# A change to a kernel

A Trainium2 kernel in raw Bass. Each change is traced through the code before it is run; then its result is given, and at the end why.

## The inputs

From the reference program:

~~~python
D_MODEL = 1024
BATCH = 1
SEQ = 256
DEPTH = 2
N_A_LAYERS = DEPTH // 2
N_B_LAYERS = DEPTH - N_A_LAYERS
D_SSM = D_MODEL
SSM_GROUP = 16
N_GROUPS = D_SSM // SSM_GROUP
STATE = 64
N_HEADS = 16
HEAD_DIM = 64
D_ATT = N_HEADS * HEAD_DIM
D_FF = 2816
CONV_W = 3
Q_BLOCK = 128
EPS = 1e-6
DT_MIN = 1e-3
DT_MAX = 1e-1
N_HEADS_A = 16
N_KV_A = 4
HEAD_DIM_A = 64
WINDOW = 128
N_HEADS_B = 8
KEY_DIM_B = 128
VAL_DIM_B = 128
CONV_K = 4
CHUNK = 64
NUM_BUCKETS = 32
MAX_DISTANCE = 128
DN_ALPHA = (2 * DEPTH) ** 0.25
DN_BETA = (8 * DEPTH) ** -0.25
LN_EPS = 1e-5
NORM_EPS = 1e-6
NEG_INF = -1e30
Q_A = N_HEADS_A * HEAD_DIM_A
KV_W = N_KV_A * HEAD_DIM_A
QK_B = N_HEADS_B * KEY_DIM_B
V_B = N_HEADS_B * VAL_DIM_B
CONV_CH = 2 * QK_B + V_B
SPLIT_SIZES = (Q_A, KV_W, KV_W, CONV_CH, N_HEADS_B, N_HEADS_B, V_B, 2 * D_MODEL)
N_IN = sum(SPLIT_SIZES)
SPLIT_POINTS = tuple(int(s) for s in np.cumsum(SPLIT_SIZES)[:-1])
_drawn_inputs = setup_inputs
def setup_inputs(seed=0):
    out = dict(first_inputs(seed))
    for name, value in second_inputs(seed + 1).items():
        if name != "x":
            out[name + "_2"] = value
    return out
def setup_inputs(seed=0):
    import zlib
    import numpy as np
    out = dict(_drawn_inputs(seed))
    spreads = {}
    factors = {'norm_mix': 5.139,
     'norm_ffn': 2.668,
     'norm_kv': 5.112,
     'norm_final': 2.723,
     'ssm_a_re': 8.0,
     'ssm_b_re': 3.231,
     'ssm_b_im': 3.204,
     'ssm_c_re': 3.255,
     'ssm_c_im': 3.207,
     'ffn_conv_b': 7.917,
     'dn_norm_g_2': 6.942,
     'sinks_2': 8.0,
     'rel_bias_2': 3.131}
    for name, (base, spread) in spreads.items():
        noise = np.random.default_rng([zlib.crc32(name.encode()), seed]).standard_normal(out[name].shape)
        drawn = base * np.exp(spread * noise) if base else spread * noise
        out[name] = __import__('jax').numpy.asarray(drawn.astype(out[name].dtype))
    for name, factor in factors.items():
        out[name] = (out[name] * factor).astype(out[name].dtype)
    return out
~~~

## The kernel

This version passes the check below. Parts that the changes do not touch are left out, as marked.

~~~python
import math
from contextlib import ExitStack
import numpy as np
import concourse.bass as bass
from concourse import mybir
F32 = mybir.dt.float32
F32R = mybir.dt.float32r
ALU = mybir.AluOpType
ACT = mybir.ActivationFunctionType
AX_X = mybir.AxisListType.X
P = 128
SEQ = 256
D = 1024
KT = D // P
TT = SEQ // P
D_FF = 2816
FT = D_FF // P
DEPTH = 2
EPS = 1e-6
# ... lines 20 to 23 left out
GROUPS, GH, ST = 64, 16, 64
PAIRS = GROUPS // 2
Q = 4
NC_ = SEQ // Q
A1, A4_, F0, A8_, A16, A32, POWERS = 0, 3, 4, 8, 9, 10, 11
RING = 4
HEADS, HD = 16, 64
# ... lines 31 to 39 left out
PK, PN = 4, 512
RAW, SPL = 2, 3
TRP = 4
# ... lines 43 to 97 left out
def plan():
    panels, gemms = [], {}
# ... lines 100 to 107 left out
        gemms[name] = cols
# ... lines 109 to 143 left out
def build(nc, T, out):
    panels, gemms = plan()
    n_panels = len(panels)
    es = ExitStack()
    with es:
        def sb(name, shape, dt=F32, stack=es):
            return stack.enter_context(nc.sbuf_tensor(name, shape, dt))
        sems = {}
        def sem(name):
            if name not in sems:
                sems[name] = es.enter_context(nc.semaphore(name))
            return sems[name]
# ... lines 156 to 161 stand in the diff
        cst = sb("cst", [P, N_CONST])
        cols = sb("cols", [P, 6, 104])
        bdw_hi = sb("bdw_hi", [P, DEPTH, KT, 16], F32R)
# ... lines 165 to 175 left out
        xT_hi, xT_lo = xT[:, :, 0, :], xT[:, :, 1, :]
        gb = sb("gb", [P, 2, D])
        tb = sb("tb", [P, 2, SEQ])
        s1 = ExitStack()
        uT = sb("uT", [P, KT, SEQ], F32, s1)
        Bm = sb("Bm", [P, 2, PAIRS, Q, 32], F32, s1)
        bu = sb("bu", [P, 2, PAIRS, NC_], F32, s1)
        CT = sb("CT", [P, 2, PAIRS, GH], F32, s1)
        Kbd = sb("Kbd", [P, 2, Q, P], F32, s1)
        tmpv = sb("tmpv", [P, 2, 1024], F32, s1)
        Dsel = sb("Dsel", [P, 8, GH], F32, s1)
        s1c = ExitStack()
# ... lines 188 to 193 stand in the diff
        s1a.close()
        s1b = ExitStack()
        CAm = sb("CAm", [P, RING, Q, 2, 4, 32], F32, s1b)
        s1b.close()
# ... lines 198 to 204 stand in the diff
        bdw = bu_flat[:, 1024:1024 + DEPTH * KT * 16].rearrange("p (i k n) -> p i k n", i=DEPTH, n=16)
# ... lines 206 to 211 stand in the diff
        u_lags = xn_flat.rearrange("p (k n) -> p k n", n=NC_)
        V1 = xn_flat.rearrange("p (k q r c) -> p r k q c", q=4, r=2, c=8)
# ... lines 214 to 220 left out
        hbuf = sb("hbuf", [P, 2, 2, SEQ], F32, s2)
# ... lines 222 to 278 left out
        acc = [es.enter_context(nc.psum_tensor(f"acc{i}", [P, 1024], F32)) for i in range(2)]
        turn_banks = [es.enter_context(nc.psum_tensor(f"trp{i}", [P, 1024], F32)) for i in range(2)]
        trp = [turn_banks[i // 2][:, 512 * (i % 2):512 * (i % 2) + 512] for i in range(TRP)]
        ftab_d = nc.dram_tensor("ftab_d", (HEADS, P, P), F32, kind="Internal").ap()
        raw_loaded = [sem(f"raw_loaded{i}") for i in range(RAW)]
        hi_ready, lo_ready, panel_used = sem("hi_ready"), sem("lo_ready"), sem("panel_used")
        acc_ready = sem("acc_ready")
        acc_freed = [sem("acc_freed0"), sem("acc_freed1")]
        use, filled = {}, {}
        n_use = n_fill = 0
        def uses(name, count, gemm=None):
            nonlocal n_use, n_fill
            use[name] = n_use
            for j in range(count):
                if gemm:
                    filled[n_use] = (panel_used, gemms[gemm][j][-1] + 1)
                else:
                    n_fill += 1
                    filled[n_use] = (acc_ready, n_fill)
                n_use += 1
# ... lines 299 to 313 left out
            return pairs_at[name, j] if (name, j) in pairs_at else use[name] + j
        uses("par", 1)
# ... lines 316 to 322 stand in the diff
        n_use += 2
        gemm_uses("glu")
        up_uses("up0"), gemm_uses("down0")
# ... lines 326 to 364 left out
        def y_tiles(f, n=1):
            return A4(use["y"] + f // 4)[:, f % 4:f % 4 + n]
        def wait_filled(eng, u):
            eng.wait_ge(*filled[u])
        def freed(u):
            return acc_freed[u % 2], 1
        tsplits = {}
# ... lines 372 to 377 left out
        for i in range(DEPTH):
            for name in ["ln0", "delta", "mixed", "ln1"] + ["ln2"] * (i < DEPTH - 1):
                tsplit_no(f"{name}_{i}")
        norms = {n: i for i, n in enumerate(
# ... lines 382 to 388 stand in the diff
            if name.startswith("ln"):
                j, i = int(name[2]), int(name[4])
                at = (i * 3 + j) * 8
                return c0[:, 48 + at:48 + at + 8], c1[:, at:at + 8]
            at = {"mix0": 0, "mix1": 8, "ffn0": 16, "ffn1": 24, "kv": 32, "final": 96}[name]
            return c0[:, at:at + 8], None
# ... lines 395 to 405 left out
        def A4(u, f=4):
            return acc[u % 2][:, :].rearrange("p (n t) -> p n t", n=f)
# ... lines 408 to 418 left out
        def A2(u):
            return acc[u % 2][:, :].rearrange("p (t n) -> p t n", t=2)
# ... lines 421 to 441 left out
        def wait_evacuated(eng, u):
            eng.wait_ge(acc_freed[u % 2], u // 2 + 1)
# ... lines 444 to 449 left out
        def _(sp):
# ... lines 451 to 457 stand in the diff
            def output_map():
                for r, name in enumerate(("ssm_c_re", "ssm_c_im")):
                    for dup in range(2):
                        sp.dma_start(c_n[:, r, :, dup, :], T[name][0].rearrange("(f q) h p -> (q h) f p", q=8)).then_inc(sem("ssm_c_in"), 16)
                sp.dma_start(cst[:, C_PAIR:], T["const_masks"][:, C_PAIR:]).then_inc(sem("masks_in"), 16)
            def parameters():
                sp.dma_start(bdw[:, :, :, :], T["w_in_2"][:, :, 4608:4624].rearrange("i (k p) n -> p i k n", p=P)).then_inc(sem("bdw_in"), 16)
                sp.dma_start(row[:, :, 0, :], T["a_log_2"].partition_broadcast(P)).then_inc(sem("misc_in"), 16)
                sp.dma_start(row[:, :, 1, :], T["dt_bias_2"].partition_broadcast(P)).then_inc(sem("misc_in"), 16)
                sp.dma_start(snk[:, :, :], T["sinks_2"].partition_broadcast(P)).then_inc(sem("misc_in"), 16)
                sp.dma_start(dng[:, :, :], T["dn_norm_g_2"].partition_broadcast(P)).then_inc(sem("misc_in"), 16)
            for p, (w, index, k0, kt, (c0, c1)) in enumerate(panels):
# ... lines 470 to 477 left out
                if p == 4:
                    output_map()
# ... lines 480 to 487 stand in the diff
                slot, half = raw[:, p % RAW, 0:kt, :], PN // 2
                if c1 == c0 + half:
                    sp.dma_start(slot, src[:, :, c0:c0 + PN]).then_inc(raw_loaded[p % RAW], 32)
                else:
                    sp.dma_start(slot[:, :, 0:half], src[:, :, c0:c0 + half]).then_inc(raw_loaded[p % RAW], 16)
                    sp.dma_start(slot[:, :, half:PN], src[:, :, c1:c1 + half]).then_inc(raw_loaded[p % RAW], 16)
            for t in range(TT):
                sp.wait_ge(sem("out_ready"), t + 1)
                sp.dma_start(out[0, t * P:t * P + P, :], x[:, t, :]).then_inc(sem("out_stored"), 16)
            sp.wait_ge(sem("out_stored"), 16 * TT)
        @block.gpsimd
        def _(pool):
            step = Steps(pool, "pool_steps")
            tt = nc.gpsimd.tensor_tensor
            ts = nc.gpsimd.tensor_scalar
            def do(ins):
                step(ins)
                step.settle()
# ... lines 506 to 569 left out
        def _(act):
# ... lines 571 to 580 left out
            def split_hi(p):
                if p >= n_panels:
                    return
                act.wait_ge(raw_loaded[p % RAW], 32 * (p // RAW + 1))
                if p >= SPL:
                    act.wait_ge(panel_used, p - SPL + 1)
                kt = panels[p][3]
                A(w_hi[:, p % SPL, 0:kt, :], raw[:, p % RAW, 0:kt, :], ACT.Copy).then_inc(hi_ready, 1)
# ... lines 589 to 597 left out
            def tsplit(name, gain=None, bias=None, groups=range(4), to=xT):
# ... lines 599 to 601 left out
                    act.wait_ge(sem("turned"), n + 1)
                    tr = trp[n % TRP][:, :].rearrange("p (k t) -> p k t", k=2)
                    if gain is None:
                        A(to_hi[:, 2 * g:2 * g + 2, :], tr, ACT.Copy).then_inc(sem("xhi_ready"), 2)
# ... lines 606 to 612 left out
                        ins.then_inc(sem("xhi_ready"), 1)
            def ffn(f):
# ... lines 615 to 636 left out
                def hidden(j, u):
# ... lines 638 to 641 left out
                    A(hT_hi[:, 2 * j:2 * j + 2, :], hbuf[:, (f * 11 + j) % 2], ACT.Copy).then_inc(sem("hhi_ready"), 1)
                gemm(f"up{f}", gate, hidden)
                gemm(f"down{f}", lambda j, u: None)
            u = use["par"]
            wait_filled(act, u)
            step(A(par[:, 0:2, :], acc[u % 2][:, 0:2 * PAIRS].rearrange("p (q k) -> p q k", q=2), ACT.Copy))
# ... lines 648 to 655 stand in the diff
                n = sum(q[1] for q in parts)
                ins = A(cols[:, i, 0:n], acc[u % 2][:, i * P:i * P + n], ACT.Copy)
                if i < 5:
                    step(ins)
# ... lines 660 to 672 stand in the diff
                    A(uT[:, 4 * j:4 * j + 4, :], A4(u), ACT.Copy).then_inc(*freed(u))
                return evacuate
            def token_lags(half, ks):
                fs = slice(4 * half, 4 * half + 4)
                for k in ks:
                    for lag in range(Q):
                        to = u_lags[32 * lag:32 * lag + 32, 16 * half + k:16 * half + 16:4, :].rearrange("p f (q c) -> p f q c", c=8)
# ... lines 680 to 699 stand in the diff
            A(ftab, acc[u % 2][0:HEADS, 0:P], ACT.Copy).then_inc(*freed(u))
            wait_evacuated(act, u)
# ... lines 702 to 708 stand in the diff
                if f >= RING:
                    act.wait_ge(sem("bu_filled"), f - RING + 1)
                A(BT[:, f % RING].rearrange("p k r m -> p (k r m)"), acc[u % 2][:, :], ACT.Copy).then_inc(*freed(u))
            def driven(f):
                act.wait_ge(sem("bu_filled"), f + 1)
                if f == 4:
                    act.wait_ge(sem("Bm_ready"), 4)
                    act.wait_ge(sem("bdw_ready"), 1)
                A(bu[:, :, 4 * f:4 * f + 4, :], trp[1 + f % 3][:, :].rearrange("p (k r c) -> p r k c", k=4, r=2), ACT.Copy).then_inc(sem("bu_copied"), 1)
# ... lines 718 to 738 stand in the diff
                    A(Kbd[:, :, :, g * GH:g * GH + GH], lags[:, 2 * h:2 * h + 2], ACT.Copy, scale=const(C_PAIR + g, 1)).then_inc(sem("Kbd_ready"), 1)
            def cam(f):
                if f >= RING:
                    act.wait_ge(sem("across_done"), 4 * (f - RING + 1))
# ... lines 743 to 774 stand in the diff
            tsplit("ffn0", *gain_of("ffn0"))
            ffn(0)
            tsplit("mix1", *gain_of("mix1"), to=qx)
            def queries(j, u):
                wait_filled(act, u)
                A(qT[:, 4 * j:4 * j + 4, :], A4(u), ACT.Copy, scale=HD ** -0.5).then_inc(*freed(u))
# ... lines 781 to 988 left out
        def _(dve):
            step = Steps(dve, "dve_steps")
            V_ = nc.vector
            def do(ins):
                step(ins)
                step.settle()
            def split_lo(p):
                if p >= n_panels:
                    return
                dve.wait_ge(hi_ready, p + 1)
                kt = panels[p][3]
                V_.tensor_tensor(w_lo[:, p % SPL, 0:kt, :], raw[:, p % RAW, 0:kt, :], w_hi[:, p % SPL, 0:kt, :].bitcast(F32),
                                 ALU.subtract).then_inc(lo_ready, 1)
# ... lines 1002 to 1018 left out
            def statistics(c, t0=0, t1=TT):
                for t in range(t0, t1):
                    step(V_.bn_stats(stat[:, t, c, :], x[:, t, c * PN:c * PN + PN]))
            def moments(t, eps, center):
                one = slice(t, t + 1)
                step.settle()
                do(V_.bn_aggr(mv[:, t, :], stat[:, t].rearrange("p c s -> p (c s)")))
                if center:
                    V_.tensor_scalar(nrm[:, 0, one], mv[:, t, 1:2], eps, None, ALU.add).then_inc(sem("var_ready"), 1)
                else:
                    do(V_.tensor_tensor(nrm[:, 2, one], mv[:, t, 0:1], mv[:, t, 0:1], ALU.mult))
                    V_.scalar_tensor_tensor(nrm[:, 0, one], nrm[:, 2, one], eps, mv[:, t, 1:2], ALU.add, ALU.add).then_inc(sem("var_ready"), 1)
            def norm(name, center=False, ts=range(TT)):
                for t in ts:
                    dve.wait_ge(sem("root_ready"), TT * norms[name] + t + 1)
                    for c in (slice(0, D),) if t == 0 else (slice(0, PN), slice(PN, D)):
                        if center:
                            ins = V_.tensor_scalar(xn[:, t, c], x[:, t, c], mv[:, t, 0:1], nrm[:, 3, t:t + 1], ALU.subtract, ALU.mult)
                        else:
                            ins = V_.tensor_scalar(xn[:, t, c], x[:, t, c], nrm[:, 3, t:t + 1], None, ALU.mult)
                        ins.then_inc(sem("xn_ready"), 1)
# ... lines 1040 to 1047 left out
            def tsplit(name, gain=None, bias=None, groups=range(4), to=xT):
                to_hi, to_lo = to[:, :, 0, :], to[:, :, 1, :]
                for g in groups:
                    n = 4 * tsplits[name] + g
                    dve.wait_ge(sem("xhi_ready"), 2 * n + 2)
                    tr = trp[n % TRP][:, :].rearrange("p (k t) -> p k t", k=2)
                    ks = slice(2 * g, 2 * g + 2)
                    if gain is None:
                        V_.tensor_tensor(to_lo[:, ks, :], tr, to_hi[:, ks, :].bitcast(F32), ALU.subtract).then_inc(sem("xlo_ready"), 2)
# ... lines 1057 to 1068 left out
                                                ALU.mult, ALU.subtract).then_inc(sem("xlo_ready"), 1)
            def add_to_x(name, to, eps, center=False, scale=None, nat=None):
                def add(u, j, ts):
                    xs = x[:, ts, j * PN:j * PN + PN]
# ... lines 1073 to 1084 left out
                    dve.wait_ge(sem("first_tokens"), residuals[name] + 1)
# ... lines 1086 to 1098 left out
            def turned(name, to=xT):
# ... lines 1100 to 1103 left out
            def ffn(f, to, eps, center=False, scale=None, nat=None):
# ... lines 1105 to 1134 left out
                def hidden(j, u):
# ... lines 1136 to 1138 left out
                    V_.tensor_tensor(hT_lo[:, ts_, :], hbuf[:, hn % 2], hT_hi[:, ts_, :].bitcast(F32), ALU.subtract).then_inc(sem("hlo_ready"), 1)
                gemm(f"up{f}", gate, hidden)
                gemm(f"down{f}", add_to_x(f"down{f}", to, eps, center, scale, nat), hold=2)
            tt, ts, stt = V_.tensor_tensor, V_.tensor_scalar, V_.scalar_tensor_tensor
# ... lines 1143 to 1148 stand in the diff
            dve.sem_inc(sem("mag_in"), 1)
            do(ts(pr(6), pr(4), 1 / TWO_PI, MAGIC, ALU.mult, ALU.add))
            do(ts(pr(6), pr(6), -MAGIC, None, ALU.add))
            for part in two_pi_parts():
                do(stt(pr(4), pr(6), -part, pr(4), ALU.mult, ALU.add))
            do(ts(pr(4), pr(4), 3.1415925, -3.1415925, ALU.min, ALU.max))
            dve.sem_inc(sem("angle_ready"), 1)
# ... lines 1156 to 1167 stand in the diff
            def powers(to, of, n, by):
                t1, t2 = (tmpv[:, i, 0:n * 2 * PAIRS].rearrange("p (n r k) -> p n r k", n=n, r=2) for i in range(2))
# ... lines 1170 to 1174 left out
            dve.wait_ge(sem("trig_ready"), 3)
# ... lines 1176 to 1185 left out
            step(tt(pr(4), pr(4), pr(7), ALU.add))
            do(tt(pr(8), pr(8), pr(2), ALU.subtract))
# ... lines 1188 to 1200 stand in the diff
            def input_rows(g):
                ks = slice(8 * g, 8 * g + 8)
                for r in range(2):
                    step(tt(deep[0][:, r], bc(b_n[:, r, ks], 1, Q), bc(W[:, F0:F0 + Q, 0, ks], 3, GH), ALU.mult))
                for r in range(2):
                    step(tt(deep[1][:, r], bc(b_n[:, 1 - r, ks], 1, Q), bc(W[:, F0:F0 + Q, 1 + r, ks], 3, GH), ALU.mult))
                step.settle()
                for r in range(2):
                    for a in range(2):
                        rows = slice(a * ST, a * ST + ST)
                        step(tt(Bm[rows, r, ks, :, a * GH:a * GH + GH].rearrange("p k l h -> p l k h"), deep[0][rows, r], deep[1][rows, r], ALU.add))
# ... lines 1212 to 1238 stand in the diff
                q = c // 8
                for r in range(2 if q > 1 else 1):
# ... lines 1241 to 1249 left out
                do(tt(to, t1, t2, ALU.add))
            for g in range(4):
# ... lines 1252 to 1259 stand in the diff
            wait_filled(dve, use["BT"] + 7)
            step(V_.memset(E[:, :, :, 0, 0], 0.0))
# ... lines 1262 to 1271 left out
            advance(E[:, :, :, 2::4], E[:, :, :, 0::4], V1[:, :, :, 0::2], A8_)
            for g in range(4):
# ... lines 1274 to 1297 stand in the diff
            def diagonal(t, hs):
                return t[:, hs, :].rearrange("p h (b q) -> p h b q", b=3)[:, :, 0::2, :]
            def scores(i):
                v, hs = spot_heads(f"z{i}"), slice(2 * i, 2 * i + 2)
                dve.wait_ge(*spot_filled(f"z{i}"))
                step(V_.tensor_tensor(diagonal(zS, hs), v.rearrange("p h (b q) -> p h b q", b=3)[:, :, 0::2, :],
                                      bc(bc(const(C_NEGL), 1, 2), 1, 2), ALU.add))
                step.settle()
                V_.tensor_copy(zS[:, hs, P:2 * P], v[:, :, P:2 * P]).then_inc(spot_freed(f"z{i}")[0], 1)
# ... lines 1307 to 1310 left out
            def remainders(i):
                dve.wait_ge(*spot_filled(f"rem{i}"))
                hs = slice(2 * i, 2 * i + 2)
                V_.tensor_tensor(zS[:, hs, :], zS[:, hs, :], spot_heads(f"rem{i}"), ALU.subtract).then_inc(spot_freed(f"rem{i}")[0], 1)
            gemm("q", lambda j, u: None if j else tsplit("kv", *gain_of("kv")))
            gemm("k", lambda j, u: None, hold=1)
# ... lines 1317 to 1327 stand in the diff
            split_lo(gemms["v1"][0][0] + SPL)
            for i in range(4):
# ... lines 1330 to 1333 left out
            for j in range(2):
                u = use["oT"] + j
                dve.wait_ge(sem("ohi_ready"), j + 1)
                V_.tensor_tensor(xT_lo[:, 4 * j:4 * j + 4, :], A4(u), xT_hi[:, 4 * j:4 * j + 4, :].bitcast(F32), ALU.subtract).then_inc(*freed(u))
# ... lines 1338 to 1342 left out
            for i in range(DEPTH):
# ... lines 1344 to 1380 left out
                def scores(n):
# ... lines 1382 to 1467 left out
                def low_part(h):
                    dve.wait_ge(sem("ahi_ready"), 2 * i + h + 1)
                    hs = slice(4 * h, 4 * h + 4)
                    V_.tensor_tensor(xT_lo[:, hs, :], qaT[:, hs, :], xT_hi[:, hs, :].bitcast(F32), ALU.subtract).then_inc(sem("alo_ready"), 1)
# ... lines 1472 to 1474 left out
                def decayed(t, half):
# ... lines 1476 to 1481 left out
                    V_.scalar_tensor_tensor(AT[:, t, hs], v[:, :, 0], DK ** -0.5, AT[:, t, hs], ALU.mult, ALU.mult).then_inc(*freed(u))
# ... lines 1483 to 1492 stand in the diff
                for t in range(TT):
# ... lines 1494 to 1498 left out
                for t in range(TT):
                    u = use[f"Z{i}_0_{t}"]
                    wait_filled(dve, u)
                    V_.tensor_tensor(UT[:, t], bc(bc(const(C_SID, BL), 1, DH), 1, 2), Z2(u), ALU.subtract).then_inc(*freed(u))
# ... lines 1503 to 1605 left out
        def _(pe):
            mm = nc.tensor.matmul
            def claim(u):
                if u >= 2:
                    pe.wait_ge(acc_freed[u % 2], u // 2)
                return acc[u % 2]
# ... lines 1612 to 1698 left out
            def by_halves(ps, out, src):
                pe.wait_ge(lo_ready, ps[-1] + 1)
                for t in range(TT):
                    tok = slice(t * P, t * P + P)
                    for p in ps:
                        _, _, k0, kt, _ = panels[p]
# ... lines 1705 to 1711 left out
                        ins.then_inc(sem("first_tokens"), 1)
            xs, hT = (xT_hi, xT_lo), (hT_hi, hT_lo)
# ... lines 1714 to 1717 left out
                    pe.wait_ge(sem("xhi_ready"), self.at + k + 1)
                def rest(self, k):
                    pe.wait_ge(sem("xlo_ready"), self.at + k + 1)
# ... lines 1721 to 1723 left out
                    pe.wait_ge(sem("yhi_ready"), k // 2 + 1)
                def rest(self, k):
                    pe.wait_ge(sem("ylo_ready"), k // 2 + 1)
# ... lines 1727 to 1733 left out
                        pe.wait_ge(sem("xlo_ready"), 2 * (n - TRP + 1))
# ... lines 1735 to 1738 left out
                    ins.then_inc(sem("turned"), 1)
            def turn_norm(name):
                if name != "mix0":
                    pe.wait_ge(sem("xlo_ready"), 8 * tsplits[name])
# ... lines 1743 to 1751 left out
                            ins.then_inc(sem("turned"), 1)
            def merged(name, j):
# ... lines 1754 to 1761 left out
                for i, p in enumerate(gemms[name][j]):
                    pe.wait_ge(lo_ready, p + 1)
                    _, _, k0, kt, _ = panels[p]
# ... lines 1765 to 1788 left out
            ins.then_inc(acc_ready, 1)
# ... lines 1790 to 1794 left out
                ins = nc.tensor.transpose(a[:, i * P:i * P + n], stage[0:n, i, :], cst[0:n, C_ID:C_ID + n])
# ... lines 1796 to 1808 stand in the diff
            def turned_inputs(f):
                a = claim(use["BT"] + f)
# ... lines 1811 to 1816 left out
                ins.then_inc(acc_ready, 1)
            def driven(f):
                if f >= 3:
                    pe.wait_ge(sem("bu_copied"), f - 2)
                if f % 4 == 0:
# ... lines 1822 to 1847 stand in the diff
            o = trp[0][:, :].rearrange("p (f l h) -> p f l h", f=8, l=Q)
            for f in range(8):
                for k in range(4):
                    rows = slice(32 * k, 32 * k + 32)
# ... lines 1852 to 1855 left out
            wait_evacuated(pe, use["ssm_in1"])
# ... lines 1857 to 1865 left out
            for f in range(8):
                y = y_tiles(f)[:, 0].rearrange("p (c q j) -> p q c j", q=8, j=Q)
                pe.wait_ge(sem("CAm_ready"), 2 * (f + 1))
                pe.wait_ge(sem("E_ready"), f // 2 + 1)
                for j in range(Q):
                    for r in range(2):
                        for k in range(4):
                            rows = slice(32 * k, 32 * k + 32)
# ... lines 1874 to 1894 left out
            def scores(i):
                a = claim_spot(f"z{i}")
                for h in range(2):
                    rows = slice(HD * h, HD * h + HD)
                    mm(a[:, h, 0:SEQ], kT[rows, i, 0:P], qT[rows, i, :], start=True, stop=True, skip_group_check=True)
                    ins = mm(a[:, h, SEQ:SW], kT[rows, i, P:SEQ], qT[rows, i, P:SEQ], start=True, stop=True, skip_group_check=True)
                ins.then_inc(spot_filled(f"z{i}")[0], 1)
            def remainders(i):
                pe.wait_ge(sem("sp_ready"), i // 2 + 1)
                a = claim_spot(f"rem{i}")
                for h in range(2):
                    s0 = spS[:, 2 * i + h, :]
# ... lines 1907 to 1935 left out
            for i in range(DEPTH):
# ... lines 1937 to 1966 left out
                def scores(n):
                    u = use[f"s{i}_{n}"]
                    a = claim(u)
                    for h in range(2):
                        rows = slice(HD * h, HD * h + HD)
                        mm(a[:, h * 512:h * 512 + P], qaT[rows, n, 0:P], kaT[rows, n // 2, 0:P], start=True, stop=True, skip_group_check=True)
                        ins = mm(a[:, h * 512 + P:h * 512 + 3 * P], qaT[rows, n, P:SEQ], kaT[rows, n // 2, :], start=True, stop=True, skip_group_check=True)
                    ins.then_inc(acc_ready, 1)
# ... lines 1975 to 2195 left out
~~~

## The check

Each version is built for the chip and then run in the instruction-level simulator with its race detector on. The run must end, and the outputs must be finite and agree with the reference within bounds. A version can fail by a data race, a semaphore race, a deadlock, NaN or inf, wrong values, a read of memory that it has not written, or a refusal by the build. The simulator fills memory that was never written with NaN and refuses most reads of bytes that still belong to an earlier tile.

## Change 1, to the kernel above

~~~diff
--- before.py
+++ after.py
@@ -156,6 +156,9 @@
         raw = sb("raw", [P, RAW, PK, PN])
         w_hi = sb("w_hi", [P, SPL, PK, PN], F32R)
         w_lo = sb("w_lo", [P, SPL, PK, PN], F32R)
+        s0 = ExitStack()
+        CA = sb("CA", [P, 4, Q, 2, P], F32, s0)
+        s0.close()
         xT = sb("xT", [P, KT, 2, SEQ], F32R)
         x = sb("x", [P, TT, D])
         xn = sb("xn", [P, TT, D])
@@ -188,6 +191,7 @@
         bsel = sb("bsel", [BUCKETS, P], F32, s1c)
         relb = sb("relb", [BUCKETS, HEADS], F32, s1c)
         pn = sb("pn", [PAIRS, 3, P], F32, s1c)
+        xf = sb("xf", [P, KT, SEQ], F32, s1c)
         s1c.close()
         s1a = ExitStack()
         BT = sb("BT", [P, RING, 4, 2, P], F32, s1a)
@@ -198,7 +202,6 @@
         s1.close()
         stage = uT[:, 0:3, :].rearrange("p a (b c) -> p (a b) c", c=P)
         c_n = gb[:, :, :].rearrange("p r (f d s) -> p r f d s", f=8, d=2)
-        CA = raw[:, :, :, :].rearrange("p s k n -> p (s k n)").rearrange("p (j r k h) -> p j r k h", j=Q, r=2, h=GH)
         E = Bm[:, 0].rearrange("p k l c -> p (k l c)").rearrange("p (r k q c) -> p r k q c", r=2, k=PAIRS, c=8)
         bu_flat = bu[:, :, :, :].rearrange("p r k c -> p (r k c)")
         b_n = bu_flat[:, 3072:4096].rearrange("p (r k h) -> p r k h", r=2, h=GH)
@@ -206,6 +209,7 @@
         bq = bu[:, :, :, :].rearrange("p r k (q c) -> p r k q c", c=8)
         W = cst[:, P:P + POWERS * 4 * PAIRS].rearrange("p (q s k) -> p q s k", s=4, k=PAIRS)
         tb_flat = tb[:, :, :].rearrange("p a t -> p (a t)")
+        y_gelu = [tb[:, :, :], Kbd[:, 0].rearrange("p j c -> p (j c)").rearrange("p (k t) -> p k t", k=2)]
         par = tb_flat[:, 0:12 * PAIRS].rearrange("p (q k) -> p q k", k=PAIRS)
         ftab = tb_flat[0:HEADS, 12 * PAIRS:12 * PAIRS + P]
         xn_flat = xn[:, :, :].rearrange("p t d -> p (t d)")
@@ -316,7 +320,7 @@
         uses("cols", 1)
         gemm_uses("ssm_in0")
         gemm_uses("ssm_in1")
-        uses("CT", 2)
+        uses("CT", 1)
         uses("ftab", 1)
         uses("BT", 8)
         use["y"] = n_use
@@ -382,7 +386,7 @@
             ["mix0", "ffn0", "mix1", "ffn1", "final"] + [f"ln{j}_{i}" for i in range(DEPTH) for j in range(3)])}
         naturals = {n: i for i, n in enumerate(["final"] + [f"ln{j}_{i}" for i in range(DEPTH) for j in range(3)])}
         residuals = {n: i for i, n in enumerate(
-            ["down0", "o", "down1"] + [n for i in range(DEPTH) for n in (f"down{2 + 2 * i}", f"wo{i}", f"down{3 + 2 * i}")])}
+            ["glu", "down0", "o", "down1"] + [n for i in range(DEPTH) for n in (f"down{2 + 2 * i}", f"wo{i}", f"down{3 + 2 * i}")])}
         shifted = {f"ln{j}_{i}": 3 * i + j for i in range(DEPTH) for j in range(3)}
         def gain_of(name):
             c0, c1 = cols[:, 0, :], cols[:, 1, :]
@@ -451,7 +455,8 @@
             sp.dma_start(pn[:, 0, :], T["ssm_a_re"][0].rearrange("(k a) p -> k (a p)", a=2)).then_inc(sem("ssm_a_in"), 16)
             sp.dma_start(pn[:, 1, :], T["ssm_a_im"][0].rearrange("(k a) p -> k (a p)", a=2)).then_inc(sem("ssm_a_in"), 16)
             sp.dma_start(pn[:, 2, 0:2], T["ssm_log_dt"][0].rearrange("(k a) -> k a", a=2)).then_inc(sem("ssm_a_in"), 16)
-            sp.dma_start(x[:, :, :], T["x"][0].rearrange("(t p) d -> p t d", p=P)).then_inc(sem("x_in"), 16)
+            for t in range(TT):
+                sp.dma_start(x[:, t, :], T["x"][0, t * P:t * P + P, :]).then_inc(sem(f"x_in{t}"), 16)
             def input_map():
                 for r, name in enumerate(("ssm_b_re", "ssm_b_im")):
                     sp.dma_start(b_n[:, r, :, :], T[name][0].rearrange("(k a) p h -> (a p) k h", a=2)).then_inc(sem("ssm_b_in"), 16)
@@ -480,8 +485,6 @@
                     parameters()
                 if p >= RAW:
                     sp.wait_ge(lo_ready, p - RAW + 1)
-                if p == SPL + 4:
-                    sp.wait_ge(sem("CAm_ready"), 16)
                 if p == SPL + 6:
                     sp.wait_ge(sem("E_ready"), 4)
                     sp.dma_start(cst[:, P:C_PAIR], T["const_masks"][:, P:C_PAIR]).then_inc(sem("masks_in"), 16)
@@ -648,8 +651,7 @@
             A(par[:, 2, :], acc[u % 2][:, 2 * PAIRS:3 * PAIRS], ACT.Exp).then_inc(*freed(u))
             step.settle()
             act.sem_inc(sem("par_ready"), 1)
-            act.wait_ge(sem("mag_in"), 1)
-            A(par[:, 5, :], par[:, 3, :], ACT.Exp).then_inc(sem("trig_ready"), 1)
+            split_hi(0)
             u = use["cols"]
             wait_filled(act, u)
             for i, parts in enumerate(COLUMN_TILES):
@@ -660,13 +662,22 @@
             step.settle()
             ins.then_inc(*freed(u))
             wait_evacuated(act, u)
+            gain, _ = gain_of("mix0")
+            for g in range(4):
+                act.wait_ge(sem("turned"), 4 * tsplits["mix0"] + g + 1)
+                for k in range(2 * g, 2 * g + 2):
+                    A(xT_hi[:, k, :], trp[g][:, k % 2 * SEQ:(k % 2 + 1) * SEQ], ACT.Copy, scale=gain[:, k:k + 1]).then_inc(sem("xhi_ready"), 1)
+                for k in range(2 * g, 2 * g + 2):
+                    A(xf[:, k, :], trp[g][:, k % 2 * SEQ:(k % 2 + 1) * SEQ], ACT.Copy, scale=gain[:, k:k + 1]).then_inc(sem("xfull_ready"), 1)
+                if g == 1:
+                    split_hi(1)
+            act.wait_ge(sem("mag_in"), 1)
+            A(par[:, 5, :], par[:, 3, :], ACT.Exp).then_inc(sem("trig_ready"), 1)
             act.wait_ge(sem("angle_ready"), 1)
             A(par[:, 11, :], par[:, 4, :], ACT.Sin).then_inc(sem("trig_ready"), 1)
             A(par[:, 6, :], par[:, 4, :], ACT.Sin, scale=0.5).then_inc(sem("trig_ready"), 1)
-            split_hi(0)
-            tsplit("mix0", *gain_of("mix0"))
-            for p in range(1, SPL):
-                split_hi(p)
+            act.wait_ge(hi_ready, 2)
+            act.sem_inc(hi_ready, 2)
             def ssm_in(j):
                 def evacuate(_, u):
                     wait_filled(act, u)
@@ -680,20 +691,21 @@
                         of = uT[32 * k:32 * k + 32, fs, :].rearrange("p f (c q j) -> p f q c j", c=8, q=8)[:, :, :, :, Q - 1 - lag]
                         A(to, of, ACT.Copy).then_inc(sem("U_ready"), 1)
             ssm_in(0)(0, use["ssm_in0"])
-            split_hi(3)
             wait_evacuated(act, use["ssm_in0"])
             token_lags(0, range(4))
-            split_hi(4)
             ssm_in(1)(0, use["ssm_in1"])
             for r in range(2):
-                u = use["CT"] + r
-                wait_filled(act, u)
-                v = acc[u % 2][:, :].rearrange("p (f k a h) -> p f k a h", f=8, k=4, a=2)
+                if r == 0:
+                    wait_filled(act, use["CT"])
+                else:
+                    act.wait_ge(sem("CT1_turned"), 1)
+                v = (turn_banks[1] if r else acc[use["CT"] % 2])[:, :].rearrange("p (f k a h) -> p f k a h", f=8, k=4, a=2)
                 for a in range(2):
                     rows = slice(a * ST, a * ST + ST)
                     step(A(CT[rows, r].rearrange("p (f k) h -> p f k h", f=8), v[rows, :, :, a, :], ACT.Copy, scale=-1.0 if r else 1.0))
                 step.settle()
-                act.sem_inc(*freed(u))
+                if r == 0:
+                    act.sem_inc(*freed(use["CT"]))
             act.sem_inc(sem("CT_ready"), 1)
             u = use["ftab"]
             wait_filled(act, u)
@@ -702,7 +714,6 @@
             act.dma_start(ftab_d, bc(ftab, 1, P)).then_inc(sem("ftab_stored"), 16)
             act.wait_ge(sem("bdw_in"), 16)
             A(bdw_hi[:, :, :, :], bdw[:, :, :, :], ACT.Copy).then_inc(sem("bdw_hi_ready"), 1)
-            split_hi(5)
             def turned_inputs(f):
                 u = use["BT"] + f
                 wait_filled(act, u)
@@ -718,21 +729,19 @@
             wait_evacuated(act, use["ssm_in1"])
             for f in range(4):
                 turned_inputs(f)
-            split_hi(6)
-            for f in range(8):
+            for f in range(4):
+                token_lags(1, range(f, f + 1))
                 driven(f)
-                if f == 0:
-                    token_lags(1, range(2))
-                if f == 1:
-                    token_lags(1, range(2, 4))
-                if f % 2 and f < 5:
+                if f % 2:
                     turned_inputs(f + 3)
                     turned_inputs(f + 4)
+            for f in range(4, 8):
+                driven(f)
             act.wait_ge(sem("K_ready"), 4)
             A(lags.rearrange("p f l h -> p (f l h)"), trp[0][:, :], ACT.Copy).then_inc(sem("lags_ready"), 1)
             act.wait_ge(sem("masks_in"), 16)
             act.wait_ge(sem("lags_ready"), 1)
-            for h in range(4):
+            def within(h):
                 if h:
                     act.wait_ge(sem("within_done"), 2 * h)
                 for g in range(8):
@@ -743,32 +752,51 @@
                 for a in range(2):
                     rows = slice(a * ST, a * ST + ST)
                     A(CAm[rows, f % RING, :, :, :, a * GH:a * GH + GH].rearrange("p j r k h -> p (j r) k h"),
-                      CA[rows, :, :, 4 * f:4 * f + 4, :].rearrange("p j r k h -> p (j r) k h"), ACT.Copy).then_inc(sem("CAm_ready"), 1)
-            for f in range(RING):
+                      CA[rows, f // 2, :, :, f % 2 * 64:f % 2 * 64 + 64].rearrange("p j r (k h) -> p (j r) k h", h=GH), ACT.Copy).then_inc(sem("CAm_ready"), 1)
+            def clear(f):
                 step(A(CAm[:, f].rearrange("p j r k c -> p (j r) (k c)"), bc(ident, 1, 2 * Q), ACT.Copy, scale=0.0))
+            within(0)
+            clear(0)
+            clear(1)
+            within(1)
+            clear(2)
+            clear(3)
+            within(2)
             step.settle()
             act.wait_ge(sem("CA_ready"), 1)
-            for f in range(RING):
-                cam(f)
+            cam(0)
+            cam(1)
+            within(3)
+            cam(2)
+            cam(3)
+            split_hi(4)
+            split_hi(5)
             act.wait_ge(sem("ftab_stored"), 16)
             for q in range(4):
                 if q < 2:
                     cam(2 * q + 4)
                     cam(2 * q + 5)
-                if q:
-                    act.wait_ge(sem("ylo_ready"), q)
+                if q >= 2:
+                    act.wait_ge(sem("ylo_ready"), q - 1)
                 act.wait_ge(sem("across_done"), 4 * (2 * q + 2))
-                ins = A(tb[:, :, :], y_tiles(2 * q, 2), ACT.Gelu_apprx_tanh)
+                ins = A(y_gelu[q % 2], y_tiles(2 * q, 2), ACT.Gelu_apprx_tanh)
                 if q % 2:
                     ins.then_inc(*freed(use["y"] + q // 2))
                     wait_evacuated(act, use["y"] + q // 2)
                 else:
                     step(ins)
                     step.settle()
-                A(xT_hi[:, 2 * q:2 * q + 2, :], tb[:, :, :], ACT.Copy).then_inc(sem("yhi_ready"), 1)
+                A(xT_hi[:, 2 * q:2 * q + 2, :], y_gelu[q % 2], ACT.Copy).then_inc(sem("yhi_ready"), 1)
+            split_hi(6)
             def glu(j, u):
                 if j >= 2:
                     act.wait_ge(sem("glu_added"), j - 1)
+                if j == 3:
+                    act.wait_ge(sem("first_tokens"), residuals["glu"] + 1)
+                    A(hbuf[:, 1, 0], A2(u)[:, 0, PN // 2:PN], ACT.Sigmoid).then_inc(sem("glu_gate"), 1)
+                    wait_filled(act, u)
+                    A(hbuf[:, 1, 1], A2(u)[:, 1, PN // 2:PN], ACT.Sigmoid).then_inc(sem("glu_gate"), 1)
+                    return
                 wait_filled(act, u)
                 A(hbuf[:, j % 2], A2(u)[:, :, PN // 2:PN], ACT.Sigmoid).then_inc(sem("glu_gate"), 1)
             gemm("glu", glu)
@@ -1143,6 +1171,20 @@
             def pr(i):
                 return par[:, i, :]
             V_.memset(Bm[ST:P, :, :, :, 0:GH].rearrange("p r k l h -> p (r k l) h"), 0.0).then_inc(sem("Bm_cleared"), 1)
+            for t in range(TT):
+                dve.wait_ge(sem(f"x_in{t}"), 16)
+                statistics(0, t, t + 1)
+                statistics(1, t, t + 1)
+                moments(t, EPS, False)
+            norm("mix0")
+            split_lo(0)
+            def input_rests(groups):
+                for g in groups:
+                    ks = slice(2 * g, 2 * g + 2)
+                    dve.wait_ge(sem("xhi_ready"), 2 * g + 2)
+                    dve.wait_ge(sem("xfull_ready"), 2 * g + 2)
+                    V_.tensor_tensor(xT_lo[:, ks, :], xf[:, ks, :], xT_hi[:, ks, :].bitcast(F32), ALU.subtract).then_inc(sem("xlo_ready"), 2)
+            input_rests(range(2))
             dve.wait_ge(sem("par_ready"), 1)
             wait_evacuated(dve, use["par"])
             do(tt(par[:, 3:5, :], par[:, 0:2, :], bc(pr(2), 1, 2), ALU.mult))
@@ -1156,12 +1198,8 @@
             do(tt(par[:, 7:9, :], par[:, 0:2, :], par[:, 0:2, :], ALU.mult))
             do(tt(pr(9), pr(7), pr(8), ALU.add))
             step(V_.reciprocal(pr(9), pr(9)))
-            dve.wait_ge(sem("x_in"), 16)
-            statistics(0)
-            statistics(1)
-            for t in range(TT):
-                moments(t, EPS, False)
-            norm("mix0")
+            split_lo(1)
+            input_rests(range(2, 4))
             def negated(q0, q1):
                 w = W[:, q0:q1]
                 do(ts(w[:, :, 1:4:2, :], bc(w[:, :, 2, :], 2, 2), -1.0, None, ALU.mult))
@@ -1188,13 +1226,9 @@
             step(tt(W[:, F0, 0, :], pr(4), pr(9), ALU.mult))
             do(tt(W[:, F0, 2, :], pr(8), pr(9), ALU.mult))
             negated(F0, F0 + 1)
-            split_lo(0)
-            tsplit("mix0", *gain_of("mix0"))
             powers(1, 0, 1, 0)
-            split_lo(1)
             powers(2, 0, 2, 1)
             powers(F0 + 1, 0, 3, F0)
-            split_lo(2)
             dve.wait_ge(sem("ssm_b_in"), 32)
             wide = [tmpv[:, i, :].rearrange("p (r k h) -> p r k h", r=2, h=GH) for i in range(2)]
             deep = [tmpv[:, i, :].rearrange("p (r l k h) -> p r l k h", r=2, l=Q, h=GH) for i in range(2)]
@@ -1212,27 +1246,25 @@
                 step.settle()
                 dve.sem_inc(sem("Bm_ready"), 1)
             dve.wait_ge(sem("Bm_cleared"), 2)
-            input_rows(0)
-            split_lo(3)
-            input_rows(1)
-            input_rows(2)
-            split_lo(4)
-            input_rows(3)
+            for g in range(4):
+                input_rows(g)
+            dve.wait_ge(panel_used, gemms["ssm_in1"][0][-1] + 1)
+            dve.wait_ge(lo_ready, 2)
+            dve.sem_inc(lo_ready, 2)
             dve.wait_ge(sem("bdw_hi_ready"), 1)
             V_.tensor_tensor(bdw_lo[:, :, :, :], bdw[:, :, :, :], bdw_hi[:, :, :, :].bitcast(F32), ALU.subtract).then_inc(sem("bdw_ready"), 1)
-            split_lo(5)
             powers(A8_, A4_, 1, A4_)
             powers(A16, A8_, 1, A8_)
             powers(A32, A16, 1, A16)
             dve.wait_ge(sem("masks_in"), 16)
             wait_evacuated(dve, use["cols"])
             tt(Dsel[:, :, :], bc(const(C_SAME, GH), 1, 8), bc(cols[:, 0, 40:48], 2, GH), ALU.mult).then_inc(sem("Dsel_ready"), 1)
-            split_lo(6)
             dve.wait_ge(sem("CT_ready"), 1)
             def output_rows(j):
                 step(tt(wide[0], CT[:, :, :, :], bc(bc(W[:, A1 + j, 0, :], 1, 2), 3, GH), ALU.mult))
                 do(tt(wide[1], CT[:, ::-1], bc(W[:, A1 + j, 2:4, :], 3, GH), ALU.mult))
-                do(tt(CA[:, j], wide[0], wide[1], ALU.add))
+                a, b = (v.rearrange("p r (q k) h -> p r q (k h)", q=4) for v in wide)
+                do(tt(CA[:, :, j].rearrange("p q r m -> p r q m"), a, b, ALU.add))
             def advance(to, old, new, power, ks=slice(0, PAIRS)):
                 n, c = ks.stop - ks.start, to.shape[-2] * 8
                 t1, t2 = (tmpv[:, i, 0:2 * n * c].rearrange("p (r k q c) -> p r k q c", r=2, k=n, c=8) for i in range(2))
@@ -1252,8 +1284,9 @@
                 output_rows(g)
                 dve.wait_ge(sem("bu_copied"), 2 * (g + 1))
                 ks = slice(8 * g, 8 * g + 8)
+                if g == 3:
+                    dve.sem_inc(sem("CA_ready"), 1)
                 advance(V1[:, :, ks], bq[:, :, ks, 0::2], bq[:, :, ks, 1::2], A4_, ks)
-            dve.sem_inc(sem("CA_ready"), 1)
             advance(V2, V1[:, :, :, 0::2], V1[:, :, :, 1::2], A8_)
             advance(V3.unsqueeze(3), V2[:, :, :, 0:1], V2[:, :, :, 1:2], A16)
             dve.wait_ge(sem("K_ready"), 4)
@@ -1274,24 +1307,37 @@
                 ks = slice(8 * g, 8 * g + 8)
                 advance(E[:, :, ks, 1::2], E[:, :, ks, 0::2], bq[:, :, ks, 0::2], A4_, ks)
                 dve.sem_inc(sem("E_ready"), 1)
+            split_lo(4)
             for q in range(4):
                 dve.wait_ge(sem("yhi_ready"), q + 1)
                 ks = slice(2 * q, 2 * q + 2)
-                V_.tensor_tensor(xT_lo[:, ks, :], tb[:, :, :], xT_hi[:, ks, :].bitcast(F32), ALU.subtract).then_inc(sem("ylo_ready"), 1)
+                V_.tensor_tensor(xT_lo[:, ks, :], y_gelu[q % 2], xT_hi[:, ks, :].bitcast(F32), ALU.subtract).then_inc(sem("ylo_ready"), 1)
+            split_lo(5)
+            split_lo(6)
             def glu(j, u):
-                dve.wait_ge(sem("glu_gate"), j + 1)
-                h = hbuf[:, j % 2]
-                V_.tensor_tensor(h, h, A2(u)[:, :, 0:PN // 2], ALU.mult).then_inc(*freed(u))
-                wait_evacuated(dve, u)
-                xs = x[:, :, j * PN // 2:(j + 1) * PN // 2]
-                V_.tensor_tensor(xs, xs, h, ALU.add).then_inc(sem("glu_added"), 1)
-                if j % 2:
-                    dve.wait_ge(sem("glu_added"), j + 1)
-                    statistics(j // 2)
+                h, xs = hbuf[:, j % 2], x[:, :, j * PN // 2:(j + 1) * PN // 2]
+                if j < 3:
+                    dve.wait_ge(sem("glu_gate"), j + 1)
+                    V_.tensor_tensor(h, h, A2(u)[:, :, 0:PN // 2], ALU.mult).then_inc(*freed(u))
+                    wait_evacuated(dve, u)
+                    V_.tensor_tensor(xs, xs, h, ALU.add).then_inc(sem("glu_added"), 1)
+                    if j % 2:
+                        dve.wait_ge(sem("glu_added"), j + 1)
+                        statistics(j // 2)
+                    return
+                for t in range(TT):
+                    dve.wait_ge(sem("glu_gate"), j + t + 1)
+                    ins = V_.tensor_tensor(h[:, t], h[:, t], A2(u)[:, t, 0:PN // 2], ALU.mult)
+                    if t:
+                        ins.then_inc(*freed(u))
+                        wait_evacuated(dve, u)
+                    else:
+                        do(ins)
+                    do(V_.tensor_tensor(xs[:, t], xs[:, t], h[:, t], ALU.add))
+                    statistics(1, t, t + 1)
+                    moments(t, EPS, False)
+                    norm("ffn0", ts=range(t, t + 1))
             gemm("glu", glu, hold=2)
-            for t in range(TT):
-                moments(t, EPS, False)
-            norm("ffn0")
             turned("ffn0")
             ffn(0, "mix1", EPS)
             turned("mix1", to=qx)
@@ -1317,11 +1363,11 @@
             for i in range(4):
                 scores(i)
             late_splits()
+            for i in range(4, 8):
+                scores(i)
             softplus(0)
             softplus(1)
             split_lo(gemms["v0"][0][0] + SPL)
-            for i in range(4, 8):
-                scores(i)
             split_lo(gemms["v0"][0][1] + SPL)
             softplus(2)
             softplus(3)
@@ -1483,10 +1529,10 @@
                     step.settle()
                 for t in range(TT):
                     scaled_rows(use[f"nat{i}v"] + t, vb[:, t], sm[:, 0, t])
+                low_part(0)
                 for t in range(TT):
                     for half in range(2):
                         decayed(t, half)
-                low_part(0)
                 def masked(t, two):
                     levels = const(C_LVL + 2 * two * BL, 2 * BL).rearrange("p (v m) -> p v m", m=BL)
                     V_.tensor_tensor(Xs[two][:, t], bc(Lc[:, t], 1, 2), bc(levels, 2, DH), ALU.mult).then_inc(sem(f"X_ready{t}"), 1)
@@ -1796,13 +1842,23 @@
             ins.then_inc(acc_ready, 1)
             turn_norm("mix0")
             features("ssm_in0", 0, use["ssm_in0"], xs, arriving=Arriving("mix0"))
-            features("ssm_in1", 0, use["ssm_in1"], xs)
+            out = A4(use["ssm_in1"])
+            claim(use["ssm_in1"])
+            pe.wait_ge(sem("xfull_ready"), KT)
+            for p in gemms["ssm_in1"][0]:
+                pe.wait_ge(raw_loaded[p % RAW], 32 * (p // RAW + 1))
+                _, _, k0, kt, _ = panels[p]
+                for n in range(4):
+                    for k in range(kt):
+                        ins = mm(out[:, n], raw[:, p % RAW, k, n * P:n * P + P], xf[:, k0 + k, :], start=k0 + k == 0 and n % 2 == 0,
+                                 stop=k0 + k == KT - 1, skip_group_check=True)
+                ins.then_inc(panel_used, 1)
             pe.wait_ge(sem("ssm_c_in"), 64)
             for r in range(2):
-                a = claim(use["CT"] + r)
+                a = turn_banks[1] if r else claim(use["CT"])
                 for f in range(8):
                     ins = nc.tensor.transpose(a[:, f * P:f * P + P], c_n[:, r, f].rearrange("p a b -> p (a b)"), ident)
-                ins.then_inc(acc_ready, 1)
+                ins.then_inc(*((sem("CT1_turned"), 1) if r else (acc_ready, 1)))
             pe.wait_ge(sem("buckets_in"), 32)
             a = claim(use["ftab"])
             mm(a[0:HEADS, 0:P], relb[:, :], bsel[:, :], start=True, stop=True).then_inc(acc_ready, 1)
@@ -1822,26 +1878,23 @@
                     pe.wait_ge(sem("U_ready"), 16 * (f // 4 + 1))
                 wait_evacuated(pe, use["BT"] + f)
                 o = trp[1 + f % 3][:, :].rearrange("p (k r c) -> p k r c", k=4, r=2)
+                lags_out = trp[0][:, :].rearrange("p (f l h) -> p f l h", f=8, l=Q)
                 for k in range(4):
+                    rows, pair = slice(32 * k, 32 * k + 32), 4 * f + k
                     for r in range(2):
-                        ins = mm(o[:, k, r], BT[:, f % RING, k, r, :], u_lags[:, 4 * f + k, :], start=k == r == 0, stop=True, skip_group_check=True)
-                ins.then_inc(sem("bu_filled"), 1)
-            def response(f):
-                o = trp[0][:, :].rearrange("p (f l h) -> p f l h", f=8, l=Q)
-                for lag in range(Q):
-                    for r in range(2):
-                        for k in range(4):
-                            rows, pair = slice(32 * k, 32 * k + 32), 4 * f + k
-                            mm(o[rows, f, lag, :], Bm[:, r, pair, lag, :], CT[:, r, pair, :], start=lag == f == r == 0, stop=r == 1, skip_group_check=True)
-            pe.wait_ge(sem("CT_ready"), 1)
+                        ins = mm(o[:, k, r], BT[:, f % RING, k, r, :], u_lags[:, pair, :], start=k == r == 0, stop=True, skip_group_check=True)
+                        if k == 3 and r == 1:
+                            ins.then_inc(sem("bu_filled"), 1)
+                        for lag in range(Q):
+                            mm(lags_out[rows, f, lag, :], Bm[:, r, pair, lag, :], CT[:, r, pair, :], start=lag == f == r == 0, stop=r == 1, skip_group_check=True)
             turned_inputs(0)
             turned_inputs(1)
             for g in range(4):
                 if g < 3:
                     turned_inputs(2 * g + 2)
                     turned_inputs(2 * g + 3)
-                response(2 * g)
-                response(2 * g + 1)
+                if g == 0:
+                    pe.wait_ge(sem("CT_ready"), 1)
                 driven(2 * g)
                 driven(2 * g + 1)
             pe.wait_ge(sem("Dsel_ready"), 1)
~~~

### Trace

1. Hunks, in order.
- `CA` becomes a tensor in closed stack `s0`, laid under `xT`.
- `xf` joins `s1c`; `y_gelu` adds a second buffer in `Kbd[:, 0]`.
- `uses("CT", 1)`; "glu" enters `residuals`.
- `x` loads per `t` on `x_in0`/`x_in1`; SP's `CAm_ready` wait goes.
- ACT: splits move, `xf` is written, `hi_ready` gets +2, CT1 comes from `turn_banks[1]`, `driven`/`within`/`cam` are reordered, glu j=3 goes by tokens.
- DVE: mix0 norm first, `input_rests`, `lo_ready` +2, `CA` layout, early `CA_ready`, glu by tokens, `scores(4..7)` and `low_part(0)` earlier.
- PE: ssm_in1 in fp32 from `raw` and `xf`, CT1, `response` merged into `driven`.

2. Bytes of `CA`. 4·4·2·128·4 = 16384 per partition; `xT` is 8·2·256·4 = 16384, so the overlay is exact. Chunk q of `CA` is 4096 bytes, the same bytes as `xT[:, 2q:2q+2]`. May DVE write `CA` while PE reads `xT` for ssm_in0? Before `output_rows`, DVE runs `dve.wait_ge(panel_used, gemms["ssm_in1"][0][-1] + 1)`. The skill page on TensorE says matmuls complete in program order, so ssm_in0 is finished too. ssm_in1 reads only `xf`.

3. `CA` against the y writes. At q=0 ACT writes chunk 0, which cam(0) and cam(1) read; `across_done` 8 depends on their `CAm_ready`. Chunk 2 is read by cam(4), cam(5), issued at q=0, and written at q=2 after `across_done` 24. Chunk 3 is read at q=1 and written after 32. Ordered. Shapes: `wide` is [P,2,32,16], split to [P,2,4,128], and `CA[:, :, j]` rearranges to the same; cam takes 64 elements = 4 pairs × 16. They agree.

4. `xf`. `s1c` holds 512+64+1536+8192 = 10304 bytes, under `BT`'s 16384, so the peak does not grow. `BT` is written after `wait_filled` of a PE transpose that follows ssm_in1 and ftab. DVE's reads of `xf` precede `xlo_ready`, which PE waited for in ssm_in0. Its writer is ACT, `xfull_ready` +1 eight times; PE waits `KT` = 8, DVE waits 2g+2. `xhi_ready` and `xlo_ready` both total 8, as later bases (`8 * tsplits[name]`) expect.

5. Panels. ssm_in0 is 0,1 and ssm_in1 is 2,3. SP loads panel 2 at `lo_ready` 1 and panel 3 at 2. PE waits `raw_loaded` 32·2 = 64 for both. Panel 4 needs `lo_ready` 3, reachable only by DVE's +2, after `panel_used` 4: raw panel 2 is no longer read. Could the +2 meet an earlier wait? DVE first waits `lo_ready` 2, so only waits for 3 and 4 are met by it. `split_hi(4)`, `(5)`, `(6)` need `panel_used` 2, 3, 4. Panel 6 waits `lo_ready` 5 from `split_lo(4)`, which comes before the `yhi_ready` waits, with `split_hi(4)` before ACT's y loop. No cycle.

6. Does SP still issue the parameter loads in time? Numbering puts `if p == 4:` at 478, `output_map()` at 479 and `parameters()` at 480, ahead of the `lo_ready` wait. So `ssm_c_in`, the first 16 of `masks_in` and `bdw_in` do not depend on panel 4's slot.

7. ssm_in1 in PSUM. Four tiles of 256 fp32: n=0,1 in one bank, n=2,3 in the next. Start is set only at k0+k=0 with n even; n=1 finds its bits clear and overwrites, and panel 3 accumulates. Zero regions follow the skill page on PSUM. Operands are both fp32 in SBUF.

8. Use numbers: par 0, cols 1, ssm_in0 2, ssm_in1 3, CT 4, ftab 5, BT 6 to 13, y 14, 15. CT frees once, and CT1 increments `CT1_turned` instead of `acc_ready`, so fill counts stay aligned. `turn_banks[1]` is trp[2], trp[3]: ACT's last mix0 read precedes `xfull_ready` 8, waited by PE. The next writer, driven(1), follows `CT_ready` at g=0.

9. Merged `driven`. Each output quadrant k of trp[0] has one start, at f=r=lag=0; other lags overwrite with clear bits at r=0 and accumulate at r=1. `o` lives in trp[1..3], so no start crosses banks. ACT's token_lags(1) gives 16 increments over f=0..3, before PE's driven(4) needs 32. turned_inputs(4),(5) need `bu_filled` 1, 2 and (6),(7) need 3, 4, all issued by PE beforehand.

10. Front order: DVE waits for mix0 results before `par_ready`. ACT reaches the mix0 groups after cols with no DVE par wait; `mag_in` moved behind them. The printed lines hold no cycle. Who raises `root_ready` is left out; no ACT line printed here does.

11. `y_gelu[1]`: `Kbd[:, 0]` is 512 elements = 2×256. At q=1 ACT waits `across_done` 16. PE's within matmuls seem to lie in left-out 1857 to 1865, ahead of across. Reuse at q=2, 3 waits `ylo_ready` 1, 2. `clear` writes `CAm` over `BT` after `K_ready` 4, which follows every driven matmul.

12. glu j=3. t=0 and t=1 of `A2(u)` are separate banks. ACT reads t=0 after `first_tokens`, DVE after `glu_gate` 4, then t=1 after 5, so no two engines meet on one bank. `statistics(1, …)` also reads columns added at j=2, and the wait for `glu_added` has gone. Is that add finished? `do(ins)` awaits a later DVE instruction; the skill page on PSUM calls the VectorE queue strict FIFO, and par's unsettled ACT read freed by its successor shows the same reliance passing. Accepted.

13. `first_tokens` for glu: PE's `by_halves` increments it, but the choice of gemms is in left-out lines. If keyed on `residuals` it works; a fixed list would hang ACT. This stays open.

14. `scores(4..7)` before softplus: z spots are freed by DVE, and panels v0[0]+SPL onward are not needed for v0's own panels. `low_part(0)` before `decayed` waits `ahi_ready`, whose predecessors are left out. No printed cycle in either.

15. Weighing: no printed line gives a race, stale read or wrong shape. The riskiest new access is DVE's `CA` over `xT`, closed by the `panel_used` wait. The remaining risk is a hang through glu's `first_tokens` or the moved waits. The forecast is a pass.

Verdict before the run: it passes the check (chance of passing: 77 in 100).

### Result

The version passed the check. It also gave the right result on a Trainium2 chip.

## Why change 1 passed

A near version failed with a data race:

~~~text
PsumBankConflict: PSUM bank conflict (core 0): DVE READ(trp0) and the earlier Activation READ(trp0) both use PSUM bank 4, partitions 0-31, and nothing orders them: the earlier instruction is Activation instruction #31 and engine DVE is only synchronized with Activation instructions through #22.
Prior Instruction I-1139 : ACT Activation out=[dt.float32@xf_set+256:[[2048, 128], [1, 256]]] in=[dt.float32@trp0_set+256:[[1024, 128], [1, 256]], 0, dt.float32@cols_set+1:[[624, 128], [1, 1]], 0] func=ActivationFunctionType.Copy  update:S[xfull_ready]++1
[cut]
~~~

From that version to this one:

~~~diff
--- before.py
+++ after.py
@@ -663,9 +663,13 @@
             ins.then_inc(*freed(u))
             wait_evacuated(act, u)
-            tsplit("mix0", *gain_of("mix0"))
-            split_hi(1)
             gain, _ = gain_of("mix0")
-            for k in range(KT):
-                A(xf[:, k, :], trp[k // 2][:, k % 2 * SEQ:(k % 2 + 1) * SEQ], ACT.Copy, scale=gain[:, k:k + 1]).then_inc(sem("xfull_ready"), 1)
+            for g in range(4):
+                act.wait_ge(sem("turned"), 4 * tsplits["mix0"] + g + 1)
+                for k in range(2 * g, 2 * g + 2):
+                    A(xT_hi[:, k, :], trp[g][:, k % 2 * SEQ:(k % 2 + 1) * SEQ], ACT.Copy, scale=gain[:, k:k + 1]).then_inc(sem("xhi_ready"), 1)
+                for k in range(2 * g, 2 * g + 2):
+                    A(xf[:, k, :], trp[g][:, k % 2 * SEQ:(k % 2 + 1) * SEQ], ACT.Copy, scale=gain[:, k:k + 1]).then_inc(sem("xfull_ready"), 1)
+                if g == 1:
+                    split_hi(1)
             act.wait_ge(sem("mag_in"), 1)
             A(par[:, 5, :], par[:, 3, :], ACT.Exp).then_inc(sem("trig_ready"), 1)
@@ -1175,5 +1179,11 @@
             norm("mix0")
             split_lo(0)
-            tsplit("mix0", *gain_of("mix0"), groups=range(2))
+            def input_rests(groups):
+                for g in groups:
+                    ks = slice(2 * g, 2 * g + 2)
+                    dve.wait_ge(sem("xhi_ready"), 2 * g + 2)
+                    dve.wait_ge(sem("xfull_ready"), 2 * g + 2)
+                    V_.tensor_tensor(xT_lo[:, ks, :], xf[:, ks, :], xT_hi[:, ks, :].bitcast(F32), ALU.subtract).then_inc(sem("xlo_ready"), 2)
+            input_rests(range(2))
             dve.wait_ge(sem("par_ready"), 1)
             wait_evacuated(dve, use["par"])
@@ -1190,5 +1200,5 @@
             step(V_.reciprocal(pr(9), pr(9)))
             split_lo(1)
-            tsplit("mix0", *gain_of("mix0"), groups=range(2, 4))
+            input_rests(range(2, 4))
             def negated(q0, q1):
                 w = W[:, q0:q1]
~~~

Mix0 could most easily have broken on the turn banks. ACT now reads each `trp[g]` twice, for `xT_hi` and for `xf`. In the near version DVE's `tsplit("mix0", ..., groups=range(2))` read `trp` as well and waited for `xhi_ready` only, while ACT issued all the `xf` copies after its own `tsplit`.

The message names ACT #31, the copy to `xf_set+256` from `trp0_set+256` (k=1), against a DVE read of `trp0` in PSUM bank 4. DVE was ordered only through ACT #22. By the PSUM page, a ScalarE read and a VectorE read on one bank and quadrant collide even though both only read. The message applies the same rule.

In this version DVE does not touch `trp` for mix0. `input_rests` computes `xf[:, ks, :]` minus `xT_hi` from SBUF, after `dve.wait_ge(sem("xfull_ready"), 2 * g + 2)`, and that wait also covers who wrote `xf`. For g=0 it waits for 2, so both k=0 and k=1 are written.

PE rewrites those banks later. It waits for `xfull_ready` at `KT` = 8, so all eight ACT copies have finished before CT1 is turned in `turn_banks[1]` or `driven` fills `trp`.

The trace in hindsight. The forecast was right. Steps 4 and 8 carry most of it: they count `xfull_ready` to 8 and order the later writer of the turn banks. Neither asks whether DVE still reads `trp` beside ACT, so the bank conflict that the near run met was not examined.

Step 5, "need `panel_used` 2, 3, 4": true. `RAW, SPL = 2, 3` makes `SPL` 3, so `p - SPL + 1` gives 2, 3, 4 for panels 4, 5 and 6.

Step 2, "ssm_in1 reads only `xf`": it also reads `raw`.

Steps 10, 11, 13 and 14 leaned on left-out lines. The pass settles, for these runs, the `root_ready` order, the `Kbd` reuse, `first_tokens` for glu and the moved scores.

To carry over. When a change adds a second PSUM reader pass on one engine, list every other engine's reads of that bank and find the wait that orders each, since ACT and DVE reads of one bank and quadrant collide too.
